# A change to a kernel

A Trainium2 kernel in raw Bass. Each change is traced through the code before it is run; then its result is given, and at the end why.

## The inputs

From the reference program:

~~~python
D_MODEL = 1024
BATCH = 1
SEQ = 256
DEPTH = 2
CHUNK = 64
HEAD_DIM = 64
D_POOL = D_MODEL // 4
POOL_WINDOWS = (2, 4, 8, 16)
N_POOL_GROUPS = len(POOL_WINDOWS)
POOL_GROUP = D_POOL // N_POOL_GROUPS
D_CHUNK = 3 * D_MODEL // 8
N_CHUNK_HEADS = D_CHUNK // HEAD_DIM
LEFT_CHUNKS = 8
BAND = (LEFT_CHUNKS + 1) * CHUNK
REL_CLIP = 128
D_SB = D_MODEL - D_POOL - D_CHUNK
N_SB_HEADS = D_SB // HEAD_DIM
SB_BLOCK = 128
D_IN = D_POOL + 3 * D_CHUNK + 3 * D_SB
D_FF = ((8 * D_MODEL // 3 + 127) // 128) * 128
N_EXPERTS = 8
TOP_K = 2
D_FF_EXPERT = D_FF
N_DENSE = (DEPTH + 1) // 2
N_MOE = DEPTH // 2
ALPHA = (2.0 * DEPTH) ** 0.25
BETA = (8.0 * DEPTH) ** -0.25
LN_EPS = 1e-5
RMS_EPS = 1e-6
NEG_INF = -1e30
DEPTH_2 = 4
N_MIXERS = 3
ROT_DIM = HEAD_DIM // 4
ROPE_THETA = 500000.0
NORM_EPS = 1e-6
D_FF_2 = 4 * D_MODEL
DIFF_HEADS = D_MODEL // (2 * HEAD_DIM)
DIFF_QK_WIDTH = DIFF_HEADS * 2 * HEAD_DIM
DIFF_V_DIM = 2 * HEAD_DIM
DENSE_Q_BLOCK = 128
MOBA_BLOCK = 256
def setup_inputs(seed=0):
    out = dict(first_inputs(seed))
    for name, value in second_inputs(seed + 1).items():
        if name != "x":
            out[name + "_2"] = value
    return out
def setup_inputs(seed=0):
    import zlib
    import numpy as np
    out = dict(_drawn_inputs(seed))
    spreads = {}
    factors = {'pool_scale': 3.129,
     'mlp_norm_g_2': 3.296,
     'diff_lam_q2_2': 4.708,
     'diff_subln_g_2': 3.842,
     'swa_b_in_2': 26.092,
     'swa_sinks_2': 18.114,
     'final_norm_g_2': 7.827}
    for name, (base, spread) in spreads.items():
        noise = np.random.default_rng([zlib.crc32(name.encode()), seed]).standard_normal(out[name].shape)
        drawn = base * np.exp(spread * noise) if base else spread * noise
        out[name] = __import__('jax').numpy.asarray(drawn.astype(out[name].dtype))
    for name, factor in factors.items():
        out[name] = (out[name] * factor).astype(out[name].dtype)
    return out
~~~

## The kernel

This version passes the check below. Parts that the changes do not touch are left out, as marked.

~~~python
import math
from contextlib import ExitStack
import concourse.bass as bass
from concourse import mybir
F32 = mybir.dt.float32
F32R = mybir.dt.float32r
I32 = mybir.dt.int32
U32 = mybir.dt.uint32
ALU = mybir.AluOpType
ACT = mybir.ActivationFunctionType
AX = mybir.AxisListType
P = 128
S, D = 256, 1024
# ... lines 14 to 25 left out
HYB, DIFF, MOBA, SWA = range(4)
KIND = [HYB, HYB, DIFF, MOBA, SWA, DIFF]
NL = len(KIND)
NSOFT = {HYB: 6, DIFF: 16, MOBA: 16, SWA: 16}
NSTICK = {HYB: 6, DIFF: 0, MOBA: 0, SWA: 0}
VW = {HYB: 64, DIFF: 128, MOBA: 64, SWA: 64}
OGRP = {HYB: 3, DIFF: 2, MOBA: 4, SWA: 4}
# ... lines 33 to 35 left out
CHUNKS = {HYB: [(1280, 512), (1792, 512), (0, 512), (512, 512), (2304, 256), (1024, 256)],
          DIFF: [(0, 512), (1024, 512), (512, 512), (1536, 512), (2048, 512), (2560, 256), (2816, 256)],
          MOBA: [(0, 512), (1024, 512), (512, 512), (1536, 512), (2048, 512), (2560, 256), (2816, 256)],
          SWA: [(1024, 256), (0, 256), (256, 256), (512, 256), (768, 256)]}
LATE = {HYB: 2, DIFF: 3, MOBA: 3, SWA: 3}
LATE_STEPS = {HYB: (0, 1, 2, 3), DIFF: (0, 1, 2, 3, 5, 8, 11, 13), MOBA: (0, 1, 2, 3, 5, 8, 11, 13),
              SWA: (0, 0, 1, 2, 5, 8)}
SPLIT_STEPS = {HYB: ((2, 3), (8, 9)), DIFF: ((3, 4), (5, 6), (9, 10), (14, 16)),
               MOBA: ((3, 4), (5, 6), (9, 10), (14, 16)), SWA: ((2, 3), (4, 6), (9, 10))}
ROPES = {DIFF: [[(0, 8), (16, 8)], [(8, 8), (24, 8)]], MOBA: [[(0, 8), (16, 8)], [(8, 8), (24, 8)]],
         SWA: [[(16, 2)], [(0, 4)]], HYB: []}
WIDTHS = {HYB: [512] * 5 + [256], DIFF: [512] * 8, MOBA: [512] * 8, SWA: [512] * 8}
# ... lines 48 to 57 left out
NAT = {HYB: 1, DIFF: 2, MOBA: 2, SWA: 2}
# ... lines 59 to 64 left out
def proj_at(l, c, t):
    return EV0[l] + (2 * t + c if c < 2 else 2 * c + t) + 1
class Plan:
    def __init__(self):
# ... lines 69 to 72 left out
        for l in range(NL):
            k = KIND[l]
            self.proj.append([self.take(w // 256, ("proj_done", proj_at(l, c, 1)))
# ... lines 76 to 133 left out
def build(nc, A, out, bias_scratch):
    with ExitStack() as ctx:
# ... lines 136 to 222 left out
        bank = [ctx.enter_context(nc.psum_tensor(f"bank{i}", [P, 512], F32)) for i in range(8)]
        ident = cst[:, C_ID:C_ID + P]
        tri = cst[:, C_TRI:C_TRI + P]
        ones = cst[:, C_ONE:C_ONE + P]
        flip8 = cst[:, C_FLIP:C_FLIP + P]
        loaded = [sem(f"raw_loaded{s}") for s in range(NR)]
        hi_ready = [sem(f"hi_ready{s}") for s in range(NR)]
        lo_ready = [sem(f"lo_ready{s}") for s in range(NR)]
        used = [sem(f"unit_used{s}") for s in range(NR)]
        gate_done, up_done = sem("gate_done"), sem("up_done")
        step_done, step_act, step_mid = sem("step_done"), sem("step_act"), sem("step_mid")
        nat_turned, nat_hi, nat_lo = sem("nat_turned"), sem("nat_hi"), sem("nat_lo")
        gate_a, gate_b, up_a, up_b = sem("gate_a"), sem("gate_b"), sem("up_a"), sem("up_b")
        silu_a, silu_b, mid_a, mid_b = sem("silu_a"), sem("silu_b"), sem("mid_a"), sem("mid_b")
        turned_a, turned_b, minus_b = sem("turned_a"), sem("turned_b"), sem("minus_b")
        high_a, high_b, low_a, low_b = sem("high_a"), sem("high_b"), sem("low_a"), sem("low_b")
        res_minus, res_low_b, minus_ready = sem("result_minus"), sem("result_low_b"), sem("minus_ready")
        gain_loaded = [sem(f"gain_loaded{i}") for i in range(3)]
        gain_used = sem("gain_used")
        cst_loaded = sem("cst_loaded")
        ident_loaded = sem("identity_loaded")
        first_half = sem("first_half_loaded")
        x_loaded = [sem(f"x_loaded{t}") for t in range(NT)]
        names = ["swa_bias", "sinks", "pool_scale", "pool_w", "lam", "subg", "rel", "pos", "router", "pool_m",
                 "toep", "iota"]
        got = {n: sem(f"{n}_loaded") for n in names}
        rel_done, rel_stored = sem("rel_reversed"), sem("rel_stored")
        dchain, achain, pchain = sem("vector_chain"), sem("scalar_chain"), sem("gpsimd_chain")
        nat_ready = sem("natural_ready")
        turned = sem("turned")
        t_hi, t_lo = sem("t_hi"), sem("t_lo")
        proj_done, proj_ev = sem("proj_done"), sem("proj_evacuated")
        acc_done = sem("acc_done")
        var_ready, root_ready = sem("var_ready"), sem("root_ready")
        x_summed, squared = sem("x_summed"), sem("squared")
        rope_done, late_rope_done = sem("rope_done"), sem("late_rope_done")
        qk_turned, qk_ready = sem("qk_turned"), sem("qk_ready")
        scored, z_read = sem("scored"), sem("z_read")
        p_ready = sem("p_ready")
        pt_done, pt_ready = sem("pt_done"), sem("pt_ready")
        pv_done, o_read = sem("pv_done"), sem("o_read")
        sp_log, sp_ready, zm_ready = sem("stick_log"), sem("stick_sp"), sem("stick_zm")
        c_done, arg_ready, w_ready = sem("stick_sums"), sem("stick_arg"), sem("stick_w")
        pool_done, pool_copied, pool_out = sem("pool_done"), sem("pool_copied"), sem("pool_out")
        pool_read, normed = sem("pool_read"), sem("parts_normed")
        act_done, h_mid, h_ready = sem("act_done"), sem("h_mid"), sem("h_ready")
        hh_ready, hl_ready = sem("hh_ready"), sem("hl_ready")
        lam_dot, lam_exp = sem("lam_dot"), sem("lam_exp")
        rope_arg, rope_sin = sem("rope_arg"), sem("rope_sin")
        router_hi_s, router_lo_s = sem("router_hi_ready"), sem("router_lo_ready")
        logits, gap, gap_exp, gates = sem("logits"), sem("gap"), sem("gap_exp"), sem("gates")
        ranked, counted = sem("ranked"), sem("counted")
        xn_hi_ready, xn_lo_ready = sem("xn_hi_ready"), sem("xn_lo_ready")
        perm_ready, perm_turned, perm_t_ready = sem("perm_ready"), sem("perm_turned"), sem("perm_t_ready")
        gathered, gather_copied = sem("gathered"), sem("gather_copied")
        ye_hi_ready, ye_lo_ready = sem("ye_hi_ready"), sem("ye_lo_ready")
        scattered, added = sem("scattered"), sem("added")
        h_turned = sem("h_turned")
        y_done, stored = sem("y_done"), sem("stored")
        w_in = [A["w_in"][0], A["w_in"][1], A["diff_w_in_2"][0], A["moba_w_in_2"][0], A["swa_w_in_2"][0],
                A["diff_w_in_2"][1]]
        w_out = [A["w_out"][0], A["w_out"][1], A["diff_w_out_2"][0], A["moba_w_out_2"][0], A["swa_w_out_2"][0],
                 A["diff_w_out_2"][1]]
        def as_k(t, k):
            return t[:, :].rearrange("p (k f) -> p k f", k=k)
        def as_rows(t):
            return t[:, :].rearrange("p (k d) -> p k d", k=2)
        def wait_used(engine, u):
            name, value = PLAN.freed[u]
            engine.wait_ge({"used": used[u % NR], "proj_done": proj_done, "gate_done": gate_done,
                            "up_done": up_done, "step_done": step_done, "gate_a": gate_a, "up_a": up_a}[name], value)
        def h_of(l):
            return h_mix if KIND[l] == HYB else h_qkv
        def tokens(e):
            return (odd_hi, odd_lo) if e % 2 else (xt_hi, xt_lo)
        def results(e):
            return [t[:, :, :].rearrange("p k s -> p (k s)").rearrange("p (t d) -> p t d", t=NT) for t in tokens(e)]
        def gather_at(i, place):
            return {(1, 2): 0, (2, 1): 1, (2, 2): 2, (3, 0): 3, (3, 1): 4, (3, 2): 5, (4, 0): 6, (4, 1): 7}.get((i, place))
        def gather_bank(e, g):
            return bank[(0, 1, 4, 5, 6, 7, 2, 3)[g] if e == 0 else 3]
        def first_late(l):
# ... lines 305 to 311 stand in the diff
        def step_bank(l, s):
            return bank[(4, 5, 0, 2 if KIND[l] == HYB else 1)[s]]
        def nat_place(l, g, t):
            return (h_f, sg)[g][:, t * 512:(t + 1) * 512]
        def nat_bank(l, t):
            return bank[(6 if KIND[l] == HYB else 2) + t]
        def nat_cols(h, g, t):
            return h[:, g].rearrange("p (f s) -> p f s", s=S)[:, :, t * P:(t + 1) * P]
        def source(q):
            return x if KIND[q // 3] == HYB and q % 3 != 1 else y
        def mixed_block(l, n):
            return (3, 0, 2, 1)[n] if KIND[l] == HYB else n
        def mixed_bank(l, s):
            b = bank[(2, 3, 0, 1)[s]]
            return (b[:, :].rearrange("p (k s) -> p k s", k=4) if s < 2 and KIND[l] != HYB else
                    b[:, :].rearrange("p (t k s) -> p t k s", t=NT, k=2))
        def mixed_cols(x_t, l, s):
            if s < 2 and KIND[l] != HYB:
                return x_t[:, 0:4, s * P:(s + 1) * P]
            n = mixed_block(l, s)
            return x_t[:, 2 * n:2 * n + 2, :].rearrange("p k (t s) -> p t k s", t=NT)
        def last_units(l):
            n = len(WIDTHS[KIND[l]])
            return PLAN.down[l][n - 2] + PLAN.down[l][n - 1]
        def late_units(l):
            return [(c, j) for c in range(first_late(l), len(CHUNKS[KIND[l]])) for j in range(len(PLAN.proj[l][c]))]
        def late_list(l):
            return [(c, j, t) for c in range(first_late(l), len(CHUNKS[KIND[l]])) for t in range(NT)
                    for j in range(len(PLAN.proj[l][c]))]
        def late_at(l, i):
            return [part for part, at in zip(late_list(l), LATE_STEPS[KIND[l]]) if at == i]
        def late_used(l, i):
            return [(PLAN.proj[l][c][j], half) for (c, j), steps in zip(late_units(l), SPLIT_STEPS[KIND[l]])
                    for half in range(2) if steps[half] == i]
        def stick_z(p):
            return z[:, 2 * p:2 * p + 2] if p < 2 else pt[:, 0:2]
        def stick_e(p):
            return (y[:, p, D_POOL:] if p < 2 else es_last[:]).rearrange("p (h c) -> p h c", h=2)
        def stick_a(p):
            return (h_mix[:, p, STICKS:STICKS + 768] if p < 2 else zm_last).rearrange("p (h c) -> p h c", h=2)
        def stick_mask(at):
            return cst[:, at:at + 384].rearrange("p c -> p () c").broadcast_to([P, 2, 384])
        def turn_bank(l, j):
            if KIND[l] == HYB:
                return bank[3 if j == 2 else 2]
            return bank[2]
        def pairs_before(l, j):
            g = (HEAD0[l] + j) // 2
            return g, g if turn_bank(l, j) is turn_bank(l, j - 2) else g - 1
        def head_qk(l, j):
            return qk[j % 2 * HD:(j % 2 + 1) * HD, (HEAD0[l] + j) // 2 % 4]
        def pt_bank(l, j):
            return bank[4 if KIND[l] == HYB and j <= 1 else 4 + j % 2]
        def head_cols(l, j):
            k = KIND[l]
            if k == HYB:
                return D_POOL + j * HD, D_POOL + D_CHUNK + j * HD, D_POOL + 2 * D_CHUNK + j * HD
            if k == DIFF:
                return j * HD, D + j * HD, 2 * D + (j // 2) * 2 * HD
            if k == MOBA:
                return j * HD, D + j * HD, 2 * D + j * HD
            return j * HD, D + (j // 8) * HD, D + 2 * HD + (j // 8) * HD
        def pair_cols(l, j):
            if j < NSTICK[KIND[l]]:
                return stick_cols(j)[0:2]
            q, k = head_cols(l, j - NSTICK[KIND[l]])[0:2]
            return q, TWICE + j // 8 * P if KIND[l] == SWA else k
        def stick_cols(j):
            base = STICKS
            return base + j * HD, base + D_SB + j * HD, base + 2 * D_SB + j * HD
        def rotate(engine, link, parts, tmp_at):
            at, todo = 0, []
            for h0, n in parts:
                heads = h_qkv[:, :, h0 * HD:(h0 + n) * HD].rearrange("p t (h c) -> p t h c", c=HD)
                x1, x2 = heads[:, :, :, 0:8], heads[:, :, :, 8:16]
                w = NT * n * 8
                tmp = [tmp_at[:, at + i * w:at + (i + 1) * w].rearrange("p (t h c) -> p t h c", t=NT, c=8)
                       for i in range(4)]
                at += 4 * w
                for i, (a, c) in enumerate(((x1, 0), (x2, 1), (x2, 0), (x1, 1))):
# ... lines 392 to 401 left out
        def _(sp):
# ... lines 403 to 483 left out
            for l in range(NL):
                for c, (col, width) in enumerate(CHUNKS[KIND[l]]):
# ... lines 486 to 495 left out
                    if c == (2 if KIND[l] == SWA else 3):
# ... lines 497 to 519 left out
        def _(pool):
# ... lines 521 to 554 left out
            for l in range(NL):
                if KIND[l] != HYB:
                    roots(2)
                if KIND[l] == SWA:
                    pool.wait_ge(rope_sin, 1)
                    for r in range(3):
                        pool.wait_ge(proj_ev, proj_at(l, 2 + r, 1))
# ... lines 562 to 568 left out
        def _(pe):
# ... lines 570 to 580 left out
            def turn_mixed(l, s):
                if KIND[l] in (MOBA, SWA):
# ... lines 583 to 591 left out
                mm.then_inc(turned, 1)
            def split_ready(u, half):
                pe.wait_ge(lo_ready[u % NR], u // NR * 2 + half + 1)
            def pool_means(l):
                pe.wait_ge(got["pool_m"], 16)
                pe.wait_ge(proj_ev, proj_at(l, 2, 1))
                pe.wait_ge(z_read, HEAD0[l] + NSTICK[HYB])
                for gp in range(2):
                    for g in range(2):
                        c = (2 * gp + g) * HD
                        for t in range(NT):
                            mm = pe.matmul(bank[gp][0:HD, g * S:(g + 1) * S], h_mix[:, t, c:c + HD],
                                           pool_m[:, t, 2 * gp + g, :], start=(t == 0), stop=(t == NT - 1))
                    mm.then_inc(pool_done, 1)
            def pool_map(l):
                pe.wait_ge(got["pool_w"], 16)
                pe.wait_ge(pool_copied, 2 * l + 2)
                for t in range(NT):
                    for g in range(4):
                        mm = pe.matmul(bank[1][:, t * D_POOL + g * HD:t * D_POOL + (g + 1) * HD],
                                       pool_t[:, g, t * P:(t + 1) * P], pool_w[:, l, g, :], start=True, stop=True)
                mm.then_inc(pool_out, 1)
            def project_part(l, c, j, t):
                units, width = PLAN.proj[l][c], CHUNKS[KIND[l]][c][1]
                u, k1 = units[j], 2048 // width
                hi, lo = as_k(whi[u % NH], k1), as_k(wlo[u % NR], k1)
                for k in range(k1):
                    if t == 0 and k % (k1 // 2) == 0:
                        split_ready(u, k // (k1 // 2))
                    kx = j * k1 + k
                    for i, (a, b) in enumerate(((xt_hi, hi), (xt_lo, hi), (xt_hi, lo))):
                        mm = pe.matmul(proj_bank(l, c, t)[:, 0:width], a[:, kx, t * P:(t + 1) * P], b[:, k, :],
                                       start=(kx == 0 and i == 0), stop=(kx == KT - 1 and i == 2))
                if j == len(units) - 1:
                    mm.then_inc(proj_done, 1)
                elif t == NT - 1:
                    mm.then_inc(used[u % NR], 1)
            def project(l):
                def tile(c, t, j):
                    if c == 0 and j == 0:
                        pe.wait_ge(t_lo, 12 * l + 2 * t + 2)
                    if c >= 2 and j == 0:
                        old = {(0, 0): (0, 0), (0, 1): (1, 0), (1, 0): (0, 1), (1, 1): (1, 1)}[c % 2, t]
                        pe.wait_ge(proj_ev, proj_at(l, *old) if c < 4 else proj_at(l, c - 2, t))
                    project_part(l, c, j, t)
                n = [len(PLAN.proj[l][c]) for c in range(2)]
                for t in range(NT):
                    for j in range(n[0]):
                        tile(0, t, j)
                    for j in range(n[1]):
                        if t == 0 and j == n[1] - 1:
                            turn(3 * l, 1)
                        tile(1, t, j)
                if KIND[l] == HYB:
                    tile(2, 0, 0)
                    pe.wait_ge(proj_ev, EV0[l] + 4)
                    turn_heads(l, 0)
                    tile(2, 1, 0)
                    turn_heads(l, 2)
                    stick_scores(l, 0)
                    tile(2, 0, 1)
                    turn_heads(l, 4)
                    stick_scores(l, 1)
                    tile(2, 1, 1)
                    stick_scores(l, 2)
                    tile(3, 0, 0)
                    pool_means(l)
                    tile(3, 1, 0)
                    pool_map(l)
                    tile(3, 0, 1)
                    if l == 0:
                        pe.wait_ge(cst_loaded, 16)
                    stick_sums(l, 0)
                    tile(3, 1, 1)
                    stick_sums(l, 1)
                    return
                for c in range(2, first_late(l)):
                    for j in range(len(PLAN.proj[l][c])):
                        for t in range(NT):
                            tile(c, t, j)
# ... lines 672 to 679 stand in the diff
                if t == 0:
                    split_ready(u, kk)
                for i, (a, b) in enumerate(((a_hi, hi), (a_lo, hi), (a_hi, lo))):
                    for half in range(2):
                        mm = pe.matmul(bank[4 + 2 * t + half][:, :], a[:, k, t * P:(t + 1) * P],
                                       b[:, kk, half * 512:(half + 1) * 512],
                                       start=begin and i == 0, stop=end and i == 2)
                return mm
            def hidden(g):
                return [h[:, g % 2].rearrange("p (f s) -> p f s", s=S) for h in (h_hi, h_lo)]
            def fold(units, g, first, between=None):
                a_hi, a_lo = hidden(g)
                for j, u in enumerate(units):
                    if j and between is not None:
                        between()
                    for t in range(NT):
                        for kk in range(2):
                            mm = fold_rows(u, a_hi, a_lo, 2 * j + kk, kk, t, first and j == 0 and kk == 0, False)
                    mm.then_inc(used[u % NR], 1)
            def turn_in_last(q, t, n, units, kk, turn_at):
                if t == 1 and n == units - 1 and kk == turn_at and q < 3 * NL:
                    turn(q, 0)
            def out_project(l):
                units, q = PLAN.out[l], 3 * l + 1
                def rows(n, t, parts=(0, 1)):
                    u, end = units[n], n == len(units) - 1
                    if end and t == 1:
                        turn(3 * l + 2, 0)
                    for kk in parts:
                        mm = fold_rows(u, xt_hi, xt_lo, 2 * mixed_block(l, n) + kk, kk, t, n == 0 and kk == 0, end and kk == 1)
                    if t == 1 and 1 in parts:
                        mm.then_inc(used[u % NR], 1)
                    elif t == 0 and end:
                        mm.then_inc(acc_done, 1)
                pe.wait_ge(t_lo, 4 * q + 2)
                rows(0, 0)
                if KIND[l] == HYB:
                    rows(1, 0)
                    turn_mixed(l, 2)
                else:
                    turn_mixed(l, 2)
                    rows(1, 0)
                turn_mixed(l, 3)
                rows(0, 1, (0,))
                pe.wait_ge(t_lo, 4 * q + 4)
                rows(2, 0)
                rows(3, 0)
                rows(0, 1, (1,))
                for n in range(1, 4):
                    rows(n, 1)
            def fold_last(l):
                hb, ng = GRP0[l] - NAT[KIND[l]], len(WIDTHS[KIND[l]])
                units = last_units(l)
                for t in range(NT):
                    for n, u in enumerate(units):
                        g = ng - 2 + n // 2
                        if t == 0 and n % 2 == 0:
                            pe.wait_ge(hl_ready, hb + g + 1)
                        for kk in range(2):
                            turn_in_last(3 * l + 3, t, n, len(units), kk, int(KIND[l] == HYB))
                            end = n == len(units) - 1 and kk == 1
                            mm = fold_rows(u, *hidden(g), 2 * (n % 2) + kk, kk, t, False, end)
                        if t == 1:
                            mm.then_inc(used[u % NR], 1)
                        elif end:
                            mm.then_inc(acc_done, 1)
            def rise(units, b, done):
                n = len(units)
                k1 = KT // n
                for j, u in enumerate(units):
                    split_ready(u, 1)
                    hi, lo = as_k(whi[u % NH], k1), as_k(wlo[u % NR], k1)
                    for f in range(2 * n):
                        for k in range(k1):
                            kx = j * k1 + k
                            for i, (a, w) in enumerate(((xt_hi, hi), (xt_lo, hi), (xt_hi, lo))):
                                mm = pe.matmul(bank[b + f // 2][:, f % 2 * S:(f % 2 + 1) * S],
                                               w[:, k, f * P:(f + 1) * P], a[:, kx, :],
                                               start=(kx == 0 and i == 0 and f % 2 == 0),
                                               stop=(kx == KT - 1 and i == 2), skip_group_check=True)
                    mm.then_inc(used[u % NR] if j < n - 1 else done, 1)
            def step(l, s, units):
                t, all_units = s // 2, step_units(l, s)
                for j in units:
# ... lines 764 to 774 left out
                    elif t == 1:
# ... lines 776 to 782 left out
            def dense(l):
# ... lines 784 to 794 left out
                if k == HYB:
                    step(l, 3, (0, 1))
                    for g in range(1, n):
# ... lines 798 to 810 left out
                        elif g < n - 1:
                            pe.wait_ge(hl_ready, hb + g)
                            fold(PLAN.down[l][g - 1], g - 1, False)
                else:
# ... lines 815 to 822 left out
                    for g in range(2, n):
# ... lines 824 to 828 left out
                        elif g < n - 1:
# ... lines 830 to 1072 left out
            def soft_heads(l):
                kind = KIND[l]
                n, dv, og = NSOFT[kind], VW[kind], OGRP[kind]
                for i in range(n + 4):
                    if i == 0:
                        for part in late_at(l, 0):
                            project_late(l, *part)
                        if kind == HYB:
                            stick_sums(l, 2)
                            pe.wait_ge(proj_ev, EV0[l] + 8)
                        if kind != HYB:
                            pe.wait_ge(rope_done, ROPE0[l] + (2 if kind == SWA else 1))
                    if i == 1:
                        pe.wait_ge(proj_ev, EV0[l] + 2 * first_late(l))
                    if i == 2 and kind == HYB:
                        pe.wait_ge(pool_read, l + 1)
                    if i == 6 and kind == HYB:
                        pe.wait_ge(proj_ev, EV0[l + 1])
                    if i in (4, 8, 12) and kind == SWA:
                        pe.wait_ge(late_rope_done, i // 4)
                    elif i == 8 and kind != HYB:
# ... lines 1094 to 1108 left out
                    if i in (2, 3) and kind == HYB:
                        if i == 2:
                            pe.wait_ge(proj_ev, proj_at(l, 4, 1))
# ... lines 1112 to 1123 left out
                    if 0 <= j < n:
                        s = SOFT0[l] + j
                        if j == 0:
                            pe.wait_ge(proj_ev, EV0[l] + {HYB: 12, SWA: 2}.get(kind, 10))
                        if j in (8, 12) and kind in (DIFF, MOBA):
                            pe.wait_ge(proj_ev, proj_at(l, 5 + (j - 8) // 4, 1))
# ... lines 1130 to 1178 left out
            def stick_sums(l, p):
                pe.wait_ge(sp_ready, STICK0[l] // 2 + p + 1)
                if p == 0:
                    pe.wait_ge(proj_ev, EV0[l] + 6)
# ... lines 1183 to 1206 left out
        def _(act):
# ... lines 1208 to 1248 left out
            def evacuate(l, c, t):
                if KIND[l] != SWA:
                    col, width = CHUNKS[KIND[l]][c]
                    act.wait_ge(proj_done, proj_at(l, c, t))
                    act.activation(h_of(l)[:, t, col:col + width], proj_bank(l, c, t)[:, 0:width],
                                   ACT.Copy).then_inc(proj_ev, 1)
            def project(l):
                for c in range(2):
                    evacuate(l, c, 0)
                for c in range(2 if KIND[l] == HYB else first_late(l)):
# ... lines 1259 to 1312 left out
            def soft_heads(l):
                kind = KIND[l]
                n = NSOFT[kind]
                for i in range(max(n + (3 if kind == DIFF else 2), 10)):
# ... lines 1317 to 1322 left out
                    if 0 <= j < n:
# ... lines 1324 to 1329 left out
                        if kind == SWA:
# ... lines 1331 to 1353 left out
            def dense(l):
# ... lines 1355 to 1375 left out
                for g in range(NAT[k], n):
# ... lines 1377 to 1382 left out
                    elif k == HYB:
# ... lines 1384 to 1399 left out
            def moe():
# ... lines 1401 to 1461 left out
                for g in range(N_EXP * NG):
# ... lines 1463 to 1486 left out
                    elif g and (i or not e):
# ... lines 1488 to 1530 left out
        def _(dve):
# ... lines 1532 to 1725 left out
            def add_bias(l, c, t):
                if KIND[l] == SWA:
                    col, width = CHUNKS[SWA][c]
                    dve.wait_ge(proj_done, proj_at(l, c, t))
                    dve.tensor_tensor(h_qkv[:, t, col:col + width], proj_bank(l, c, t)[:, 0:width],
                                      swa_bias[:, col:col + width], ALU.add).then_inc(proj_ev, 1)
            def project(l):
                for c in range(2):
                    add_bias(l, c, 0)
                for c in range(2 if KIND[l] == HYB else first_late(l)):
# ... lines 1736 to 1739 left out
                    if KIND[l] == SWA:
# ... lines 1741 to 1746 left out
            def turn_pairs(l, part, evacuated):
                if l == 2 and part == 0:
                    dve.wait_ge(rope_sin, 1)
                dve.wait_ge(proj_ev, evacuated)
                ins = rotate(dve, link, ROPES[KIND[l]][part], rope_tmp[:, part])
                if KIND[l] == SWA and part == 0:
# ... lines 1753 to 1758 left out
            def finish_group(l, order, soft):
# ... lines 1760 to 1772 left out
                else:
                    j0 -= NSTICK[kind]
                    j = slice(j0, j0 + og)
                    if kind == SWA:
# ... lines 1777 to 1798 left out
            def soft_heads(l):
                kind = KIND[l]
                n = NSOFT[kind]
                mask = cst[:, {HYB: C_CHUNK, SWA: C_WINDOW}.get(kind, C_CAUSAL):][:, 0:384]
                if kind == SWA:
# ... lines 1804 to 1807 left out
                for i in range(n + 4):
# ... lines 1809 to 1812 left out
                    if i % 2 == 1 and i < n:
                        for j in (i - 1, i):
# ... lines 1815 to 1818 left out
                            start = minus_sinks[:, j:j + 1] if kind == SWA else 3e38
# ... lines 1820 to 2111 left out
            for l in range(NL):
# ... lines 2113 to 2117 left out
                if KIND[l] == SWA:
# ... lines 2119 to 2187 left out
~~~

## The check

Each version is built for the chip and then run in the instruction-level simulator with its race detector on. The run must end, and the outputs must be finite and agree with the reference within bounds. A version can fail by a data race, a semaphore race, a deadlock, NaN or inf, wrong values, a read of memory that it has not written, or a refusal by the build. The simulator fills memory that was never written with NaN and refuses most reads of bytes that still belong to an earlier tile.

## Change 1, to the kernel above

~~~diff
--- before.py
+++ after.py
@@ -305,7 +305,7 @@
             return len(CHUNKS[KIND[l]]) - LATE[KIND[l]]
         def proj_bank(l, c, t):
             if c >= first_late(l):
-                return bank[(3, 5)[t] if KIND[l] == HYB else 3]
+                return bank[(3, 5)[t] if KIND[l] == HYB or KIND[l] == SWA and c == first_late(l) else 3]
             return bank[4 + c + 2 * t] if c < 2 else bank[4 + 2 * (c % 2) + t]
         def step_units(l, s):
             return PLAN.gate[l][0] if KIND[l] == HYB and s % 2 == 0 else PLAN.up[l][0 if KIND[l] == HYB else s % 2]
@@ -672,8 +672,10 @@
             def project_late(l, c, j, t):
                 if KIND[l] == HYB and c > first_late(l):
                     pe.wait_ge(proj_ev, proj_at(l, c - 1, t))
-                elif KIND[l] != HYB and j == 0 and (c, t) != (first_late(l), 0):
+                elif KIND[l] != HYB and j == 0 and (c > first_late(l) or t == 1 and KIND[l] != SWA):
                     pe.wait_ge(proj_ev, proj_at(l, c, t) - 1)
+                elif KIND[l] == SWA and t == 1:
+                    pe.wait_ge(proj_ev, proj_at(l, 1, 0))
                 project_part(l, c, j, t)
             def fold_rows(u, a_hi, a_lo, k, kk, t, begin, end):
                 hi, lo = as_rows(whi[u % NH]), as_rows(wlo[u % NR])
~~~

### Trace

1. Hunks in order.
   - `proj_bank`: for SWA with `c == first_late(l)`, t=0 gives bank 3 and t=1 gives bank 5. Before, both gave bank 3.
   - `project_late`, first `elif`: SWA's (first_late, t=1) no longer takes `proj_ev >= proj_at(l, c, t) - 1`.
   - `project_late`, new `elif`: SWA parts with t=1 that reach it wait for `proj_at(l, 1, 0)`.

2. Numbers. SWA is l=4 with five chunks and LATE 3, so first_late = 2. All widths are 256, so each chunk has one unit (j=0 only) and k1 = 8. `proj_at` offsets from EV0 are c0t0 1, c1t0 2, c0t1 3, c1t1 4, c2t0 5, c2t1 6, c3t0 7, c3t1 8, c4t0 9, c4t1 10. Early banks from `bank[4 + c + 2 * t]` are c0t0 4, c1t0 5, c0t1 6, c1t1 7.

3. Which branch does each kind take?
   - HYB: `KIND[l] != HYB` fails, and so does the SWA test, so it is unchanged.
   - DIFF and MOBA: `c > first_late(l) or t == 1` equals the old `(c, t) != (first_late(l), 0)`.
   - SWA c2t0: no wait, as before. SWA c2t1: the new wait, EV0+2. SWA c3 and c4: the first branch through `c > first_late(l)`, as before.
   - In `proj_bank`, `and` binds tighter than `or`, so only SWA c2 moves.

4. Is bank 5 free when c2t1 starts there? Its previous layer-4 tenant is c1t0, read by `add_bias(l, 1, 0)`, which ends in `.then_inc(proj_ev, 1)`. For SWA only the Vector engine adds to `proj_ev`, because ACT's `evacuate` skips it. `project` on DVE takes (0,0), then (1,0), so EV0+2 means that c1t0 has been read. The increment rides on the reading instruction, which is the completion signal that the Trainium skill's PSUM page asks for. The bank is drained.

5. Does the reader follow the move? `add_bias` reads `proj_bank(l, c, t)[:, 0:width]` after `proj_done >= proj_at(l, c, t)`, and the matmul writes through the same function. Both land on bank 5. The first matmul has `start=(kx == 0 and i == 0)`, so old contents are overwritten.

6. Who writes bank 5 next, and is c2t1 read by then? `pt_bank(l, 1)` is bank 4+1 = 5. `LATE_STEPS[SWA] = (0, 0, 1, 2, 5, 8)` puts c2t0 and c2t1 at i=0, c3t0 at i=1 and c3t1 at i=2. c3t0 waits `proj_at(l, 3, 0) - 1` = EV0+6, the evacuation of c2t1. Head 1's probabilities need its scores and DVE's pair work, which runs at odd i for `(i - 1, i)`. The exact PE line of that transpose is left out. The printed loop to n + 4 and this dependency place it after step 1's scores, so bank 5 is clear.

7. Bank 3: c2t0 writes, and c3t0 overwrites after EV0+6. DVE increments in order, so c2t0 (EV0+5) is read too. c3t1 at EV0+7, c4t0 at EV0+8 and c4t1 at EV0+9 serialise the rest. While DVE reads bank 3 for c2t0, PE may write bank 5; those are different banks, so no collision follows.

8. The removed wait gave PE EV0+5 early, which also covered c0t1 and c1t1 (banks 6 and 7). Does later work lean on it? After the i=0 late parts comes `pe.wait_ge(rope_done, ROPE0[l] + 2)`. The rotation spans all t of K heads `(16, 2)` and query heads `(0, 4)`, and `turn_pairs` waits on `proj_ev` first; this consumes chunks 0 and 1 for both tiles, EV0+4. At i=1, `proj_ev >= EV0[l] + 2 * first_late(l)` is again EV0+4. The values at t=1 for head 0 come from EV0+3, already covered although the j == 0 wait names only EV0+2.

9. Could a cycle appear? The PE wait is lower than before, and `proj_done` still counts c2t0 as 5 and c2t1 as 6. DVE's waits are satisfied in the same order, so there is none.

10. Weights: c2's t=1 `proj_done` still releases the unit as `proj_at(l, c, 1)` in PLAN, and `split_ready` stays at t=0. Pool's `proj_ev >= proj_at(l, 2 + r, 1)` keeps its meaning. Score and PV banks are left out; nothing printed puts them on bank 5 at step 0.

11. Forecast: it should pass. The riskiest access is the c2t1 matmul into bank 5. On entry it is closed by `pe.wait_ge(proj_ev, proj_at(l, 1, 0))`, and on exit by c3t0's wait at EV0+6. The residual risk is an unprinted user of bank 5 during steps 0 and 1.

Verdict before the run: it passes the check (chance of passing: 86 in 100).

### Result

The version passed the check. It also gave the right result on a Trainium2 chip.

## Why change 1 passed

A near version failed with a data race:

~~~text
PsumBankConflict: PSUM bank conflict (core 0): PE WRITE(bank5) and the earlier DVE READ(bank5) both use PSUM bank 5, partitions 0-31, and nothing orders them: the earlier instruction is DVE instruction #1388 and engine PE is only synchronized with DVE instructions through #1386.
Prior Instruction I-32460 : DVE TensorTensor wait:S[proj_done]>=54 out=[dt.float32@h_qkv_set:[[6144, 128], [1, 256]]] in=[dt.float32@bank5_set:[[512, 128], [1, 256]], dt.float32@swa_bias_set:[[1536, 128], [1, 256]]] op=AluOpType.add  update:S[proj_evacuated]++1
[cut]
~~~

From that version to this one:

~~~diff
--- before.py
+++ after.py
@@ -675,4 +675,6 @@
                 elif KIND[l] != HYB and j == 0 and (c > first_late(l) or t == 1 and KIND[l] != SWA):
                     pe.wait_ge(proj_ev, proj_at(l, c, t) - 1)
+                elif KIND[l] == SWA and t == 1:
+                    pe.wait_ge(proj_ev, proj_at(l, 1, 0))
                 project_part(l, c, j, t)
             def fold_rows(u, a_hi, a_lo, k, kk, t, begin, end):
~~~

The easiest break is chunk 2, t=1 of the SWA layer (l=4), which `proj_bank` now sends to bank 5. That bank last held chunk 1, t=0 (`bank[4 + c + 2 * t]` gives 4+1+0), and `add_bias(l, 1, 0)` on the Vector engine reads it there. PE must not write before that read has finished.

The new `pe.wait_ge(proj_ev, proj_at(l, 1, 0))` orders the two. In the printed code `proj_ev` rises for SWA in `add_bias`, by `.then_inc(proj_ev, 1)` on the reading instruction itself, and `project` on that engine takes (0,0), then (1,0). EV0+2 therefore means that bank 5 has been read.

The near version lacks only this branch, so PE went straight to `project_part`. Its message names PE WRITE(bank5) against a TensorTensor that waits `proj_done` >= 54 and adds 256 columns of `swa_bias`. EV0 is left out, but the printed chunk counts give 12+12+14+14 = 52, so 54 is chunk 1, t=0. The message says that PE was synchronized only through #1386, while the read is #1388.

The deciding rule comes from the message and from the Trainium skill's PSUM page: two engines on one bank and quadrant must be ordered.

The trace in hindsight. The forecast was right. Step 4 decided it: it named `add_bias(l, 1, 0)` as the read to be waited out, and the near version's message shows that read as the one that races. 

Step 6 rests on left-out lines for where the transpose of head 1 into bank 5 stands on PE. Step 8 rests on left-out lines for the `evacuated` value passed to `turn_pairs`. Step 10 leaves the score and PV banks open. The pass in the simulator closes these doubts for the checker; the right result on the chip is a separate run and shows no harm there.

To carry over. When a matmul output moves to another PSUM bank, find the last reader of that bank and check that a wait on PE covers that read, as here through the increment carried by the reading instruction.
